# A change to a kernel

A Trainium2 kernel in raw Bass. Each change is traced through the code before it is run; then its result is given, and at the end why.

## The inputs

From the reference program:

~~~python
D_MODEL = 1024
BATCH = 1
SEQ = 512
DEPTH = 1
GDN_HEADS = 4
GDN_HEAD_DIM = 128
GDN_WIDTH = GDN_HEADS * GDN_HEAD_DIM
GDN_CONV = 4
GDN_CHUNK = 64
DIL_HEADS = 8
DIL_HEAD_DIM = 64
DIL_WIDTH = DIL_HEADS * DIL_HEAD_DIM
DIL_PATTERNS = ((128, 1), (512, 4), (2048, 16))
BAND_BLOCK = 128
MIX_WIDTH = GDN_WIDTH + DIL_WIDTH
IN_COLS = 3 * GDN_WIDTH + GDN_WIDTH + 2 * GDN_HEADS + 3 * DIL_WIDTH
D_FF = 2816
FFN_CONV = 3
EPS = 1e-6
DEPTH_2 = 2
GRID_W = 64
CTX_LEN = 256
EXPAND = 2
D_INNER = EXPAND * D_MODEL
HG_HEAD_DIM = 128
HG_HEADS = D_INNER // HG_HEAD_DIM
HG_STREAMS = 5
FT_GROUPS = 8
FT_GROUP_DIM = D_INNER // FT_GROUPS
CHUNK = 64
N_MIXERS = 2
N_HGRN = (DEPTH_2 + 1) // 2
N_FOURIER = DEPTH_2 // 2
_drawn_inputs = setup_inputs
def setup_inputs(seed=0):
    out = dict(first_inputs(seed))
    for name, value in second_inputs(seed + 1).items():
        if name != "x":
            out[name + "_2"] = value
    return out
def setup_inputs(seed=0):
    import zlib
    import numpy as np
    out = dict(_drawn_inputs(seed))
    spreads = {}
    factors = {'norm1_w': 3.5,
     'gdn_norm_w': 6.387,
     'norm2_w': 4.152,
     'final_norm_w': 2.822,
     'ctx_2': 8.0,
     'c_ctx_2': 8.0,
     'ada_b_2': 5.586,
     'norm_g_2': 3.419,
     'hg_lb_logits_2': 6.839,
     'hg_norm_g_2': 6.336}
    for name, (base, spread) in spreads.items():
        noise = np.random.default_rng([zlib.crc32(name.encode()), seed]).standard_normal(out[name].shape)
        drawn = base * np.exp(spread * noise) if base else spread * noise
        out[name] = __import__('jax').numpy.asarray(drawn.astype(out[name].dtype))
    for name, factor in factors.items():
        out[name] = (out[name] * factor).astype(out[name].dtype)
    return out
~~~

## The kernel

This version passes the check below. Parts that the changes do not touch are left out, as marked.

~~~python
from contextlib import ExitStack
import numpy as np
import concourse.bass as bass
from concourse import mybir
F32 = mybir.dt.float32
F32R = mybir.dt.float32r
U32 = mybir.dt.uint32
ALU = mybir.AluOpType
ACT = mybir.ActivationFunctionType
AX = mybir.AxisListType
P = 128
T = 512
# ... lines 13 to 23 left out
CT = 256
# ... lines 25 to 38 left out
NROWS = _at
NV = 3 * P
assert NROWS <= NV
BLOCKS = 12
SQ_ADDS = {1: 0, 2: 6, 3: 12, 5: 24, 6: 30}
SQ_SUMS = {1: 0, 2: 2, 3: 4, 5: 10, 6: 12}
def host_constants():
    i = np.arange(P)
    ident = np.eye(P)
    upper = (i[:, None] <= i[None, :]) * 1.0
    lev = []
    for h in [1, 2, 4, 8, 16, 32, 64]:
        same = (i[:, None] // (2 * h)) == (i[None, :] // (2 * h))
        first, second = (i // h) % 2 == 0, (i // h) % 2 == 1
        lev.append((same & first[:, None] & second[None, :]) * 1.0)
    cnt = []
    for dist in [3, 2, 1, 0]:
        d = i[:, None] - i[None, :] + dist * P
        cnt.append(((d >= 0) & (d <= 128)) * 1.0 + ((d >= 0) & (d % 4 == 0)) + ((d >= 0) & (d % 16 == 0)))
    cnt = np.concatenate(cnt, 1)
    neg = np.where(cnt > 0, 0.0, -1e30)
    cf = np.concatenate([ident, upper] + lev + [cnt, neg], 1).astype(np.float32)
    m = [np.eye(P)]
    for h in [1, 2, 4, 8, 16, 32, 64]:
        same = (i[:, None] // (2 * h)) == (i[None, :] // (2 * h))
        m.append(same & ((i[:, None] // h) % 2 != (i[None, :] // h) % 2))
    hm = np.stack(m, 1).astype(np.uint32)
    hc = np.stack([hm[i, :INNER, B * (i // B) + q] for q in range(B)], 2).astype(np.uint32)
    c = np.arange(GDIM)
    turn = 2 * np.pi * (np.outer(c, c) % GDIM) / GDIM
    dch = np.concatenate([np.cos(turn), np.sin(turn)], 1).astype(np.float32)
    t = np.arange(T)
    u = np.arange(T // 2 + 1)
    s = 1.0 / np.sqrt(T * GDIM)
    dtok = (s * np.concatenate([np.cos(2 * np.pi * (np.outer(t, u) % T) / T),
                                np.sin(2 * np.pi * (np.outer(t, u[1:-1]) % T) / T)], 1)).astype(np.float32)
    pick = np.zeros((P, 2), np.float32)
    pick[np.arange(4) * 32, 0] = pick[np.arange(4) * 32 + 1, 1] = 1.0
    return {"cf": cf, "hm": hm, "hc": hc, "dch": dch, "dtok": dtok, "pick": pick}
def make_units():
    units, tiles = [], []
    def add(w, rows, col, x, start=True, stop=True, ctx=False, back=0):
        if start:
            tiles.append([])
        tile = len(tiles) - 1 - back
        tiles[tile].append(sum(u["lin"] for u in units))
# ... lines 85 to 99 stand in the diff
        for s in range(5):
            add("hg_w_in", (0, 8), s * E_IN + hd * P, "h", ctx=s in (1, 2, 3))
    for n in range(EARLY):
        add("hg_w_out", (0, 8), n * P, "h", stop=False)
    for n in range(EARLY):
        add("hg_w_out", (8, 8), n * P, "g", start=False, back=EARLY - 1 - n)
    for n in range(EARLY, KT):
        add("hg_w_out", (0, 8), n * P, "h", stop=False)
        add("hg_w_out", (8, 8), n * P, "g", start=False)
    for half in range(2):
        for gi in range(4 * half, 4 * half + 4):
            for part in range(2):
                for c in range(2):
                    add("ft_w_in", (0, 8), part * E_IN + (2 * gi + c) * P, "f" if part == 0 else "h")
        for n in range(KT):
            add("ft_w_out", (8 * half, 8), n * P, "g")
    lin = 0
    seen = [0] * NST
    for n, u in enumerate(units):
        u["slot"], u["load"] = n % NST, n // NST
        if u["lin"]:
            u["lin_no"] = lin
            lin += 1
    return units, tiles
def view(ap, dims, off=0):
    return bass.AP(tensor=ap.tensor, offset=ap.offset + off, ap=[list(ap.ap[0])] + [list(x) for x in dims])
def build(nc, d, out, upto=99, debug=None):
    units, tiles = make_units()
    lin_units = [u for u in units if u["lin"]]
    n_lin = len(lin_units)
    ctx = ExitStack()
    with ctx:
        sems = {}
        def S(name):
            if name not in sems:
                sems[name] = ctx.enter_context(nc.semaphore("s_" + name))
            return sems[name]
        base = 16640
        assert nc.sbuf_base <= base
        def at(name, kib, shape, dt=F32):
            size = int(np.prod(shape[1:])) * 4
            assert base + kib * 1024 + size <= 229360, name
            return nc.alloc_sbuf_tensor_at(name, shape, dt, offset=int(base + kib * 1024))
# ... lines 143 to 151 left out
        V = at("V", 120, [P, NV])
# ... lines 153 to 165 left out
        raw = at("raw", A0 + 56, [P, 2, T + 8])
# ... lines 167 to 215 left out
        craw = at("craw", W0, [P, KT, CT])
        ctxtok = at("ctxtok", W0 + 8, [P, 2, D])
        dtok = at("dtok", A0, [P, TT, T])
        dch = at("dch", A0 + 8, [P, 2, 2 * GDIM])
        uT = at("uT", A0 + 12, [P, 2, T])
        zs = at("zs", A0 + 16, [P, 2, T])
        x2tok = at("x2tok", A0 + 20, [P, TT, D])
        zsg = at("zsg", A0 + 20, [P, 2, T])
        qsn = at("qsn", A0 + 24, [P, 2, T])
        yf = at("yf", A0 + 28, [P, 2, T])
        yg = at("yg", A0 + 32, [P, 2, T])
        ftmp = at("ftmp", A0 + 36, [P, 2, T])
        fh = at("fh", A0 + 42, [P, KT, T], F32R)
        fl = at("fl", A0 + 58, [P, KT, T], F32R)
        otok = at("otok", A0 + 42, [P, TT, D])
        xg = at("xg", A0 + 58, [P, KT, T])
        rscol = small[:, 240:244]
        sscol, r1col = small[:, 244:248], small[:, 192:196]
        bank = [ctx.enter_context(nc.psum_tensor(f"bank{i}", [P, 512], F32)) for i in range(8)]
        mcol = bank[7][:, 2 * P:2 * P + 96]
        def vcol(name, i=0):
            c = ROWS[name][0] + i
            return V[:, c:c + 1]
        def head_square(h):
            return (sq, hf)[h // 2][:, h % 2, :]
        halfeps = small[:, 0:1]
        eps2 = small[:, 3:4]
        pick = small[:, 1:3]
        ada = small[:, 32:128]
        lb, oml = small[:, 128:160], small[:, 160:192]
        acoef = small[:, 192:240]
        beta, ggc, gcc, egc, kec = (gs[:, 16 * i:16 * i + 16] for i in range(5))
        ab = gs[:, 80:96]
        t1, t2 = gs[:, 96:128], gs[:, 128:160]
        mx, nmx, den, rden = gs[:, 160:192], gs[:, 192:224], gs[:, 224:256], gs[:, 256:288]
        block = ctx.enter_context(nc.Block())
        def raw_view(u):
            return view(stage[:, u["slot"], 0, 0:1], [[2 * P, 4], [1, 2 * P]])
        def tile_last(t):
            return tiles[t][-1]
        def behind(t):
            return tiles[t][1:] if T_HO <= t < T_HO + EARLY else tiles[t]
        FIRST = {}
        for t_no in range(len(tiles)):
# ... lines 260 to 266 stand in the diff
        def high_no(l):
            return l + 1 - sum(w < l for w in whole_units)
        def whole(k):
            return hw[:, k, :]
        HF = {2: 0, 3: 1, 4: 2}
        ffn_tiles = []
        t_no = T_UP
        for r in ROUND:
            ffn_tiles.append((t_no, t_no + 2 * len(r)))
            t_no += 2 * len(r) + KT
        ft_tiles = [T_FT, T_FT + 16 + KT]
        def shift(l, s):
            return lambda k: ada[:, (24 * l + k) * 2 + s:(24 * l + k) * 2 + s + 1]
        def gate(l):
            return lambda k: ada[:, (24 * l + 16 + k) * 2:(24 * l + 16 + k) * 2 + 1]
        def coef(i):
            return lambda k: acoef[:, 8 * i + k:8 * i + k + 1]
        @block.sync
        def _(sp):
            for a in range(TT):
                sp.dma_start(xtok[:, a, :], d["x"][0, a * P:(a + 1) * P, :]).then_inc(S("x_in%d" % a), 16)
            sp.dma_start(ident[:], d["cf"][:, 0:P]).then_inc(S("ident_in"), 16)
            weights = {"w_in": d["w_in"][0], "w_out": d["w_out"][0], "w_up": d["w_up"][0], "w_down": d["w_down"][0],
                       "hg_w_in": d["hg_w_in_2"][0], "hg_w_out": d["hg_w_out_2"][0],
                       "ft_w_in": d["ft_w_in_2"][0], "ft_w_out": d["ft_w_out_2"][0]}
            def load(u):
                k0, nk = u["rows"]
                if u["w"] == "ada_w":
                    sp.dma_start(raw_view(u), d["ada_w_2"][u["layer"]][k0 * P:(k0 + nk) * P, u["col"]:u["col"] + 2 * P].rearrange(
                        "(k p) c -> p k c", p=P)).then_inc(S(f"stage_in{u['slot']}"), 16)
                    return
                w = weights[u["w"]]
                sp.dma_start(stage[:, u["slot"], 0:nk, :],
                             w[k0 * P:(k0 + nk) * P, u["col"]:u["col"] + P].rearrange("(k p) c -> p k c", p=P)
                             ).then_inc(S(f"stage_in{u['slot']}"), 16)
            for u in units[:NST]:
                load(u)
            sp.dma_start(cst[:, 0:P], d["cf"][:, P:2 * P]).then_inc(S("cst_in"), 16)
            sp.dma_start(gmask[:], d["hm"][:, 1:8, :]).then_inc(S("cst_in"), 16)
            sp.dma_start(dcnt[:], d["cf"][:, 9 * P:13 * P]).then_inc(S("cst_in"), 16)
            sp.dma_start(dneg[:], d["cf"][:, 13 * P:17 * P]).then_inc(S("cst_in"), 16)
            sp.dma_start(pick, d["pick"]).then_inc(S("cst_in"), 16)
            sp.dma_start(t1[0:1, 0:4], d["a_log"]).then_inc(S("cst_in"), 16)
            sp.dma_start(t1[0:1, 4:8], d["dt_bias"]).then_inc(S("cst_in"), 16)
            sp.dma_start(w8[:], d["w_in"][0, :, O_BA:O_BA + 8].rearrange("(k p) c -> p k c", p=P)).then_inc(S("cst_in"), 16)
            for u in units[NST:]:
                sp.wait_ge(S(f"stage_free{u['slot']}"), u["load"])
                if u["lin"] and u["tile"] == T_UP and u["start"]:
                    sp.wait_ge(S("pv_done"), DH_N // 2)
                    sp.dma_start(ctxtok[:], d["ctx_2"][0].rearrange("(a p) c -> p a c", p=P)).then_inc(S("late_in"), 16)
                if u["lin"] and u["tile"] == T_HG and u["start"]:
                    sp.wait_ge(S("flo"), FT)
                    sp.dma_start(hmask[:], d["hc"]).then_inc(S("late_in"), 16)
                if u["lin"] and u["tile"] == T_HO + 4 and u["start"]:
                    sp.wait_ge(S("y_lo"), HG)
                    sp.dma_start(dtok[:], d["dtok"].rearrange("(a p) c -> p a c", p=P)).then_inc(S("late_in"), 16)
                    sp.dma_start(dch[:], d["dch"].rearrange("(a p) c -> p a c", p=P)).then_inc(S("late_in"), 16)
                load(u)
            for a in (0, 2, 1, 3):
                if a < 2:
                    sp.wait_ge(S("x_final"), KT + 2 + a)
                else:
                    sp.wait_ge(S("out_ready"), KT + a - 2)
                sp.dma_start(out[0, a * P:(a + 1) * P, :], otok[:, a, :]).then_inc(S("stored"), 16)
            sp.wait_ge(S("stored"), 64)
        class Own:
            def __init__(self, eng, chain):
                self.eng, self.chain, self.n, self.past = eng, chain, {}, []
            def __call__(self, ins, name=None, value=None):
                name = name or self.chain
                self.n[name] = value or self.n.get(name, 0) + 1
                ins.then_inc(S(name), 1)
                self.past = self.past[-3:] + [(name, self.n[name])]
            def settle(self, back=0):
                name, value = self.past[-1 - back]
                self.eng.wait_ge(S(name), value)
        def evac_name(t):
            return f"evac{t % NLIN}"
        @block.tensor
        def _(pe):
            pos = [0]
            def unit(u, first_x=None, between=iter(()), ks=None, slots=(1, 5)):
                slot, nk = u["slot"], u["rows"][1]
                if not u["lin"]:
# ... lines 351 to 356 stand in the diff
                    w = raw_view(u)
                    for k in range(4):
                        mm = pe.matmul(bank[7][32 * k:32 * k + 32, 0:2 * P], silp[:, 4 * kh + k, :], w[:, k, :],
                                       start=(kh == 0), stop=(kh == 1))
                    mm.then_inc(S(f"stage_free{slot}"), 1)
                    return
                l, t = u["lin_no"], u["tile"]
                xh, xl = {"h": (hh, hl), "g": (gh, gl), "f": (fh, fl)}[u["x"]]
                pe.wait_ge(S(f"stage_free{slot}"), u["load"] + 1)
                if u["start"] and t >= NLIN:
                    pe.wait_ge(S(evac_name(t)), t // NLIN)
                s = l % NSPLIT
                ks = ks or list(range(nk))
                for k in ks:
                    if callable(first_x):
                        first_x(u, k)
                    elif first_x:
                        pe.wait_ge(S(first_x[0]), first_x[1] + k + 1)
                    a, b = u["start"] and k == ks[0], u["stop"] and k == ks[-1]
                    pe.matmul(bank[t % NLIN][:], wh[:, s, k, :], xh[:, k, :], start=a, stop=False)
                    pe.matmul(bank[t % NLIN][:], wh[:, s, k, :], xl[:, k, :], start=False, stop=False)
                    mm = pe.matmul(bank[t % NLIN][:], wl[:, s, k, :], xh[:, k, :], start=False, stop=b)
                    if k in slots:
                        next(between, None)
                if u["ctx"]:
                    next(between, None)
                    ci = 3 * ((t - T_HG) // 5) + (t - T_HG) % 5 - 1
                    half = [0, CT, 0][ci % 3]
                    if ci == 0:
                        pe.wait_ge(S("ada1"), 1)
                    if ci:
                        pe.wait_ge(S("cevac"), ci)
                    for k in range(nk):
                        a, b = k == 0, k == nk - 1
                        o = bank[7][:, half:half + CT]
                        pe.matmul(o, wh[:, s, k, :], ch[:, k, :], start=a, stop=False)
                        pe.matmul(o, wh[:, s, k, :], cl[:, k, :], start=False, stop=False)
                        mm = pe.matmul(o, wl[:, s, k, :], ch[:, k, :], start=False, stop=b)
                mm.then_inc(S("unit_done"), 1)
            def mod_columns(j):
                pe.wait_ge(S("mod_ev"), j + 1)
                for i in range(2):
                    c = 2 * P + 2 * (2 * j + i)
                    mm = pe.matmul(bank[7][:, c:c + 2], modrow[:, j % 2, i * P:(i + 1) * P], pick, start=True, stop=True)
                mm.then_inc(S("mod_mm"), 1)
            def whole_tile(t):
                u = units[pos[0]]
# ... lines 404 to 411 left out
            def units_to(tile, first_x=None, between=iter(())):
                while True:
                    u = units[pos[0]]
# ... lines 415 to 443 left out
            def first_products(k):
                u = units[0]
# ... lines 446 to 456 left out
            for a in range(3):
                n = min(P, NROWS - a * P)
                mm = pe.transpose(bank[4][:, a * P:a * P + n], rowsT[0:n, a, :], ident[0:n, 0:n])
            mm.then_inc(S("rows_T"), 1)
# ... lines 461 to 539 left out
            def modulation(step):
                if step - 1 in MOD_STEP:
                    mod_columns(MOD_STEP[step - 1])
                if step in MOD_STEP:
                    for _ in range(2):
                        unit(units[pos[0]])
# ... lines 546 to 637 left out
                if c < TT - 1:
                    for h in range(4):
                        mm = pe.matmul(bank[5][:, h * P:(h + 1) * P], G["kend"][:, h, :], G["u"][:, h, :], start=True, stop=True)
                    mm.then_inc(S("ds"), 1)
                if c < TT - 1:
                    scores(n + 1)
                modulation(n)
            attention_tail(32)
            modulation(32)
            weigh(3)
            assert units[pos[0]]["lin"]
            for h in range(4):
                pe.wait_ge(S("l2_sq"), 9 + h)
                pe.matmul(bank[3 + h][:], ones[:], head_square(h), start=True, stop=True).then_inc(S("l2_sum"), 1)
            first = units[pos[0]:pos[0] + 2]
            pe.wait_ge(S("ob_lo"), 4)
            for u in first:
                assert u["w"] == "w_out"
                w, o = u["lin_no"] % NSPLIT, bank[u["tile"] % NLIN]
                pe.wait_ge(S(f"stage_free{u['slot']}"), u["load"] + 1)
                pe.wait_ge(S(evac_name(u["tile"])), u["tile"] // NLIN)
                for k in range(4, KT):
                    pe.matmul(o[:], wh[:, w, k, :], gh[:, k, :], start=(k == 4), stop=False)
                    pe.matmul(o[:], wh[:, w, k, :], gl[:, k, :], start=False, stop=False)
                    pe.matmul(o[:], wl[:, w, k, :], gh[:, k, :], start=False, stop=False)
            for k in range(4):
                pe.wait_ge(S("oa_lo"), k + 1)
                for u in first:
                    w, o = u["lin_no"] % NSPLIT, bank[u["tile"] % NLIN]
                    pe.matmul(o[:], wh[:, w, k, :], gh[:, k, :], start=False, stop=False)
                    pe.matmul(o[:], wh[:, w, k, :], gl[:, k, :], start=False, stop=False)
                    mm = pe.matmul(o[:], wl[:, w, k, :], gh[:, k, :], start=False, stop=(k == 3))
                    if k == 3:
                        mm.then_inc(S("unit_done"), 1)
            pos[0] += 2
            for n in range(2, KT):
                units_to(T_OUT + n)
            for part in range(2):
                sum_of(1, part)
            pairs = 0
            for r, (t0, t1_) in enumerate(ffn_tiles):
                for j in range(len(ROUND[r])):
                    if r == 0 and j == 0:
# ... lines 681 to 686 stand in the diff
                            pe.wait_ge(S("late_in"), 16)
                        if j >= 2:
                            pe.wait_ge(S("cx_ev"), j - 1)
                        for a in range(2):
                            mm = pe.transpose(bank[4 + j % 2][:, a * P:(a + 1) * P], ctxtok[:, a, j * P:(j + 1) * P], ident[:])
                        mm.then_inc(S("cx_T"), 1)
                if r < 2:
                    units_to(t1_, ("flo", pairs))
                    if r == 1:
                        for part in range(2):
                            sum_of(2, part, CT)
                    units_to(t1_ + KT - 1)
                else:
                    for n in range(KT):
                        units_to(t1_ + n, ("flo", pairs) if n == 0 else None)
                    double_sum()
                pairs += len(ROUND[r])
            def turn_values(h):
                tv = T_HG + 5 * h + 3
                pe.wait_ge(S(evac_name(tv)), tv // NLIN + 1)
                if h:
                    pe.wait_ge(S("osq"), h)
                    pe.wait_ge(S("y_pre"), h)
                for a in range(TT):
                    mm = pe.transpose(bank[6][:, a * P:(a + 1) * P], vT[:, a * P:(a + 1) * P], ident[:])
                mm.then_inc(S("b6"), 1)
                if h:
                    pe.wait_ge(S("st_ev"), 2 * h)
                pe.wait_ge(S("kq_rdy"), h + 1)
                for a in range(4):
                    mm = pe.transpose(bank[5][:, a * P:(a + 1) * P], kcx[:, a // 2, (a % 2) * P:(a % 2 + 1) * P], ident[:])
                mm.then_inc(S("b6"), 1)
                for a in range(2):
                    mm = pe.transpose(bank[4][:, a * P:(a + 1) * P], vcT[:, 0, a * P:(a + 1) * P], ident[:])
                mm.then_inc(S("b6"), 1)
            def context_state(h):
                pe.wait_ge(S("b6e"), 4 * h + 3)
                for dr in range(2):
                    for a in range(2):
                        mm = pe.matmul(bank[6][:, dr * P:(dr + 1) * P], ctok[:, 0, (2 * dr + a) * P:(2 * dr + a + 1) * P],
                                       st2[:, CT + a * P:CT + (a + 1) * P], start=(a == 0), stop=(a == 1))
                mm.then_inc(S("b6"), 1)
            def level(h, li):
# ... lines 730 to 814 left out
            for h in range(HG + 1):
# ... lines 816 to 825 left out
                else:
                    next(steps, None)
                    for n in range(EARLY):
                        unit(units[pos[0]], heads_in if n == 0 else None, steps, slots=range(KT))
# ... lines 830 to 840 left out
            for n in range(KT):
                t = T_HO + n
                for _ in range(1 if n < EARLY else 2):
                    unit(units[pos[0]], heads_in if n == 0 else None)
# ... lines 845 to 901 left out
            assert pos[0] == len(units)
# ... lines 903 to 910 left out
        def _(act):
            do = Own(act, "act_chain")
            A = nc.scalar
            def high(l):
                if l >= n_lin or l in whole_units:
                    return
                u = lin_units[l]
                act.wait_ge(S(f"stage_in{u['slot']}"), 16 * (u["load"] + 1))
                if l >= NSPLIT:
                    act.wait_ge(S("unit_done"), l - NSPLIT + 1)
                nk = u["rows"][1]
                do(A.activation(wh[:, l % NSPLIT, 0:nk, :], stage[:, u["slot"], 0:nk, :], ACT.Copy), "hi_ready")
            def highs_behind(t):
                for l in behind(t):
                    if l + NSPLIT < tiles[T_OUT][0] or l >= tiles[T_OUT][0]:
                        high(l + NSPLIT)
# ... lines 927 to 964 left out
                    act.wait_ge(S("l2_sum"), n + 1)
                    if n >= 2:
                        act.wait_ge(S("l2_done"), n - 1)
                    do(A.activation(hf[:, n % 2, :], bank[4 + n % 2][:], ACT.Ln, scale=eps_scale, bias=halfeps), "l2_ln")
                between()
                for n in (i, i + 1):
                    act.wait_ge(S("l2_ln"), n + 1)
                    do(A.activation(hf[:, n % 2, :], hf[:, n % 2, :], ACT.Exp, scale=-0.5), "l2_rs")
            def col_square(i, src):
                if i >= 2:
                    act.wait_ge(S("l2_sum"), i - 1)
                do(A.activation(sq[:, i % 2, :], src, ACT.Square), "l2_sq")
            def mod_rows(j):
                u = raw_last[j]
                act.wait_ge(S(f"stage_free{u['slot']}"), u["load"] + 1)
                if j >= 2:
                    act.wait_ge(S("mod_mm"), j - 1)
                do(A.activation(modrow[:, j % 2, :], bank[7][:, 0:2 * P], ACT.Copy), "mod_ev")
            def rows_in(name, src):
                r0, n = ROWS[name]
                done = 0
                while done < n:
                    a = r0 + done
                    k = min(n - done, P - a % P)
                    act.dma_start(rowsT[a % P:a % P + k, a // P, :], src[done:done + k, :]).then_inc(S("rows_in"), 16)
                    rows_in.count += 16
                    done += k
            rows_in.count = 0
            rows_in("norm1", d["norm1_w"].rearrange("a (k p) -> (a k) p", p=P))
            rows_in("norm2", d["norm2_w"].rearrange("a (k p) -> (a k) p", p=P))
            rows_in("final1", d["final_norm_w"].rearrange("(k p) -> k p", p=P))
            rows_in("conv", d["conv_qkv_w"].rearrange("a i (k p) -> (a i k) p", p=P))
            rows_in("gdn_norm", d["gdn_norm_w"])
            rows_in("hg_norm", d["hg_norm_g_2"])
            rows_in("norm_g", d["norm_g_2"].rearrange("a (k p) -> (a k) p", p=P))
            rows_in("final_g", d["final_g_2"].rearrange("(k p) -> k p", p=P))
            lbl = d["hg_lb_logits_2"].rearrange("l s (k p) -> l (s k) p", p=P)
            rows_in("lb0", lbl[0])
            rows_in("lb1", lbl[1])
            rows_in("ada_b", d["ada_b_2"].rearrange("a (k p) -> (a k) p", p=P))
            rows_in("c", d["c_2"].rearrange("a (k p) -> (a k) p", p=P))
            rows_in("c_ctx", d["c_ctx_2"].rearrange("(k p) -> k p", p=P))
            rows_in("ffn_conv", d["ffn_conv_w"].rearrange("a i (k p) -> (a i k) p", p=P))
# ... lines 1008 to 1016 stand in the diff
            do(A.activation(r1col, r1col, ACT.Exp, scale=-0.5), "rs_ready")
# ... lines 1018 to 1023 stand in the diff
                if k in (3, 7):
                    high(1 if k == 3 else 2)
            act.wait_ge(S("set_dve"), 5)
            do(A.activation(lb, lb, ACT.Exp))
            do(A.activation(oml, oml, ACT.Exp), "lb_exp")
            def silu_conv(t):
                act.wait_ge(S("conv_done"), t + 1)
                do(A.activation(qkv[:, t, :], hf[:, t % 2, :], ACT.Silu), "silu_done")
            act.wait_ge(S("set_dve"), 3)
            do(A.activation(silp[:, :, 0], V[:, ROWS["c"][0]:ROWS["c"][0] + 8], ACT.Silu), "silc_ready")
            do(A.activation(silp[:, :, 1], V[:, ROWS["c_ctx"][0]:ROWS["c_ctx"][0] + 8], ACT.Silu), "silc_ready")
            def square_pair(i, last):
                if i < last:
                    for n in (i, i + 1):
                        col_square(n, qkv[:, n, :])
            for t in range(28):
                finish_tile(t)
                if t < 12:
                    if t == 0:
                        act.wait_ge(S("set_dve"), 6)
                    if t >= 2:
                        act.wait_ge(S("conv_done"), t - 1)
                    evac(t, A.activation(raw[:, t % 2, 3:3 + T], bank[t % NLIN][:], ACT.Copy))
                elif t < 16:
                    evac(t, A.activation(zT[:, t - 12, :], bank[t % NLIN][:], ACT.Silu))
                else:
                    evac(t, A.activation(bqkv[:, t - 16, :], bank[t % NLIN][:], ACT.Copy))
                if 1 <= t <= 12:
                    silu_conv(t - 1)
                if t == 15:
                    act.wait_ge(S("silu_done"), 12)
                    square_pair(0, 8)
                if t in range(16, 24, 2):
                    col_roots(t - 16, 1.0, lambda: square_pair(t - 14, 8))
                if t == 14:
                    act.wait_ge(S("cst_in"), 8 * 16)
                    do(A.activation(w8h[:], w8[:], ACT.Copy), "gate_act")
                if t == 23:
                    act.wait_ge(S("gate_pe"), 1)
                    do(A.activation(rs[0:8, :], bank[3][0:8, :], ACT.Copy), "gate_act")
                if t == 24:
                    act.wait_ge(S("gate_pe"), 2)
                    b3 = bank[3][:, 0:32].rearrange("p (a c) -> p a c", c=8)
# ... lines 1067 to 1102 left out
            def modulated(n):
                if n in MOD_STEP:
                    mod_rows(MOD_STEP[n])
# ... lines 1106 to 1122 left out
                    attention_tail(8 * c + l)
                    weights(8 * c + l)
                    modulated(8 * c + l)
                act.wait_ge(S("uw"), c + 1)
                do(A.activation(G["u"][:], heads4(bank[6]), ACT.Copy))
                do(A.activation(G["wkT"][:], heads4(bank[5]), ACT.Copy), "uwe")
                attention_tail(8 * c + 7)
                weights(8 * c + 7)
                act.wait_ge(S("o"), c + 1)
                do(A.activation(oT[:, :, tok], heads4(bank[4]), ACT.Copy), "o_ev")
                if c == TT - 1:
                    do.settle()
                    for h in range(4):
                        do(A.activation(head_square(h), oT[:, h, :], ACT.Square), "l2_sq")
                modulated(8 * c + 7)
            attention_tail(32)
            pair_high(3)
            high(tiles[T_OUT][0])
            for h in range(4):
                act.wait_ge(S("l2_sum"), 9 + h)
                do(A.activation(head_square(h), bank[3 + h][:], ACT.Ln, scale=1.0 / P, bias=halfeps), "l2_ln")
            high(tiles[T_OUT][0] + 1)
            for h in range(4):
                act.wait_ge(S("l2_ln"), 9 + h)
                do(A.activation(head_square(h), head_square(h), ACT.Exp, scale=-0.5), "l2_rs")
            high(tiles[T_OUT][0] + 2)
            for h in range(4):
                act.wait_ge(S("oa"), h + 1)
                do(A.activation(gh[:, h, :], oT[:, h, :], ACT.Copy), "oa_hi")
            residual_tiles(T_OUT, 1)
            root(rs, bank[3], value=SQ_SUMS[2])
            for k in range(KT):
                act.wait_ge(S("x_whole"), k + 1)
                do(A.activation(hh[:, k, :], whole(k), ACT.Copy), "hh_ready")
            highs_behind(T_OUT + KT - 1)
            p = 0
            for r, (t0, t1_) in enumerate(ffn_tiles):
                for j in range(len(ROUND[r])):
                    for half in range(2):
                        t = t0 + 2 * j + half
                        finish_tile(t)
                        if p == 0:
                            act.wait_ge(S("fraw_zero"), 1)
# ... lines 1166 to 1171 stand in the diff
                    do(A.activation(gh[:, j, :], facc[:, 2 * (p % 2) + 1, :], ACT.Copy), "fhi")
                    p += 1
                    if r == 1:
                        act.wait_ge(S("cx_T"), j + 1)
                        do(A.activation(craw[:, j, :], bank[4 + j % 2][:, 0:CT], ACT.Copy), "cx_ev")
                        square_of(2, j, craw[:, j, :], "cx_ev", j + 1, CT)
                if r == 2:
                    residual_tiles(t1_, 3)
                    break
                for n in range(KT):
                    finish_tile(t1_ + n)
                    if r == 1 and n == 0:
                        root(rs, bank[3], CT, value=SQ_SUMS[3])
                    if r == 1:
                        split_high(2, ch, CT, shift(0, 1), n)
            root(rs2, bank[4], value=SQ_SUMS[5] - 2, bias=eps2)
            for k in range(KT):
                act.wait_ge(S("hf_ready"), KT * HF[3] + k + 1)
                do(A.activation(whole(k), whole(k), ACT.Identity, bias=shift(0, 0)(k)), "x_whole")
            highs_behind(T_HG - 1)
            for k in range(KT):
                act.wait_ge(S("x_whole"), KT + k + 1)
                do(A.activation(hh[:, k, :], whole(k), ACT.Copy), "hh_ready")
            root(rs, bank[3], value=SQ_SUMS[5])
            def aux_early(g):
                act.wait_ge(S("b6"), 4 * g + 1)
                do(A.activation(vt[:], bank[6][:], ACT.Copy), "b6e")
                act.wait_ge(S("b6"), 4 * g + 2)
                do(A.activation(ctok[:, 0, :], bank[5][:], ACT.Copy), "b6e")
                act.wait_ge(S("b6"), 4 * g + 3)
                do(A.activation(st2[:, CT:2 * CT], bank[4][:, 0:CT], ACT.Copy), "b6e")
            def aux_states(g):
                act.wait_ge(S("b6"), 4 * g + 4)
                do(A.activation(view(ST[:, 0, 0, 0:1], [[7 * P, 2], [1, P]]), bank[6][:, 0:CT].rearrange("p (d c) -> p d c", c=P),
                                ACT.Copy), "b6e")
            def place_keys(g, dr):
                act.wait_ge(S("lv_mm"), STEPS * g + 9 + dr)
                do(A.activation(KC[:, dr, 0:3 * P], bank[5 - dr][:, 0:3 * P], ACT.Copy), "ke_ev")
            def place_scores(g):
                act.wait_ge(S("lv_mm"), STEPS * g + 8)
                if g:
                    act.wait_ge(S("o_mm"), g)
                do(A.activation(MT[:], bank[4][:].rearrange("p (a c) -> p a c", c=P), ACT.Copy), "mt_ev")
# ... lines 1215 to 1235 left out
            for h in range(HG + 1):
# ... lines 1237 to 1272 left out
                if h == HG:
                    for l in range(tiles[T_HO][0], tiles[T_HO][0] + EARLY):
                        high(l + NSPLIT)
# ... lines 1276 to 1358 left out
        def _(dve):
# ... lines 1360 to 1428 left out
            dve.wait_ge(S("V_ready"), 1)
# ... lines 1430 to 1435 left out
            L0 = V[:, ROWS["lb0"][0]:ROWS["lb0"][0] + 32]
            L1 = V[:, ROWS["lb1"][0]:ROWS["lb1"][0] + 32]
# ... lines 1438 to 1451 left out
            do(X.memset(raw[:, :, 0:3], 0.0), "set_dve")
            for t in range(12):
# ... lines 1454 to 1460 left out
                a, r = hf[:, t % 2, :], raw[:, t % 2, :]
# ... lines 1462 to 1556 left out
                for l in range(1, 7):
                    attention_tail(8 * c + l)
                    front(8 * c + l)
                    mask = view(gmask[:, l, :], [[0, 4], [1, P]])
                    if l < 6:
                        dve.wait_ge(S("XA"), 5 * c + l)
                        do(X.copy_predicated(G["xx"][:], mask, b4), "xx_upd")
                    dve.wait_ge(S("XX"), 6 * c + l)
                    if l < 6:
                        do(X.copy_predicated(G["xt"][:], mask, b5), "x_upd")
                    else:
                        do(X.tensor_copy(G["xt"][0:64, :, 64:P], b5[0:64, :, 64:P]), "x_upd")
                attention_tail(8 * c + 7)
                front(8 * c + 7)
                dve.wait_ge(S("uwe"), c + 1)
                if c:
                    dve.wait_ge(S("PS"), c)
                    do(X.tensor_tensor(G["u"][:], G["u"][:], bank[3][:].rearrange("p (h c) -> p h c", c=P), ALU.subtract), "u")
                else:
                    do(X.tensor_copy(small[:, 250:251], small[:, 0:1]), "u")
                if c < TT - 1:
                    dve.wait_ge(S("ds"), c + 1)
                    if c == 0:
                        do(X.tensor_copy(G["st"][:], b5), "st_upd")
                    else:
                        for h in range(4):
                            do(X.scalar_tensor_tensor(G["st"][:, h, :], G["st"][:, h, :], G["eg"][:, h, P - 1:P],
                                                      bank[5][:, h * P:(h + 1) * P], ALU.mult, ALU.add),
                               "st_upd" if h == 3 else None)
            attention_tail(32)
            pair_low(3)
            for l in range(tiles[T_OUT][0], tiles[T_OUT][0] + 2):
                weight_low(l)
            def delta_low(h):
                dve.wait_ge(S("oa_hi"), h + 1)
                do(X.tensor_tensor(gl[:, h, :], oT[:, h, :], gh[:, h, :].bitcast(F32), ALU.subtract), "oa_lo")
            for i in range(8, 12):
                h = i - 8
                dve.wait_ge(S("l2_rs"), i + 1)
                do(X.scalar_tensor_tensor(oT[:, h, :], oT[:, h, :], vcol("gdn_norm"), head_square(h), ALU.mult, ALU.mult), "l2_done")
                do.settle()
                do(X.tensor_tensor(oT[:, h, :], oT[:, h, :], zT[:, h, :], ALU.mult), "oa")
                if h:
                    delta_low(h - 1)
# ... lines 1601 to 1607 stand in the diff
            def coefficients(i, l, s):
                g0 = ROWS["norm_g"][0] + 8 * l
                do(X.scalar_tensor_tensor(acoef[:, 8 * i:8 * i + 8], view(ada, [[2, 8]], (24 * l + 8) * 2 + s), 1.0, V[:, g0:g0 + 8],
                                          ALU.add, ALU.mult))
            coefficients(0, 0, 0)
            coefficients(1, 0, 1)
            do.settle(1)
            do(X.tensor_tensor(acoef[:, 24:32], acoef[:, 0:8], V[:, ROWS["final1"][0]:ROWS["final1"][0] + KT], ALU.mult))
            do(X.memset(epsones[:], EPS))
            do(X.memset(eps2, EPS * EPS))
            do(X.memset(fraw[:, :, 0:2], 0.0), "fraw_zero")
            for n in range(KT):
                residual(T_OUT + n, n)
                running(1, n)
                if n < KT - 1:
                    weights_behind(T_OUT + n)
            dve.wait_ge(S("rs_ready"), 2)
            whole_norm(T_UP, lambda k: vcol("norm2", k), rs, "x_whole", 1)
            weights_behind(T_OUT + KT - 1)
            p = 0
            for r, (t0, t1_) in enumerate(ffn_tiles):
                for j in range(len(ROUND[r])):
                    for half in range(2):
                        t = t0 + 2 * j + half
                        jj = ROUND[r][j] + half * FT
                        weights_behind(t)
                        dve.wait_ge(S(evac_name(t)), t // NLIN + 1)
                        i = 2 * (p % 2) + half
                        a, w = facc[:, i, :], fraw[:, i, :]
                        do(X.tensor_scalar(a, w[:, 0:T], vcol("ffn_conv", jj), None, ALU.mult))
                        for k in range(1, 3):
                            do.settle()
                            do(X.scalar_tensor_tensor(a, w[:, k:k + T], vcol("ffn_conv", 2 * FT * k + jj), a, ALU.mult, ALU.add),
                               "fconv" if k == 2 else None)
                    dve.wait_ge(S("fsilu"), p + 1)
                    do.settle()
                    do(X.tensor_tensor(a, a, fg[:, p % 2, :], ALU.mult), "fprod")
                    dve.wait_ge(S("fhi"), p + 1)
                    do(X.tensor_tensor(gl[:, j, :], a, gh[:, j, :].bitcast(F32), ALU.subtract), "flo")
                    p += 1
                    if r == 1:
                        running(2, j - 1, CT)
                for n in range(KT):
# ... lines 1651 to 1672 left out
            dve.wait_ge(S("mod_mm"), 2 * BLOCKS)
            do(X.tensor_tensor(ada[:, 48:96:2], mcol[:, 48:96:2], V[:, bias + 24:bias + 48], ALU.add), "ada1")
# ... lines 1675 to 1916 left out
~~~

## The check

Each version is built for the chip and then run in the instruction-level simulator with its race detector on. The run must end, and the outputs must be finite and agree with the reference within bounds. A version can fail by a data race, a semaphore race, a deadlock, NaN or inf, wrong values, a read of memory that it has not written, or a refusal by the build. The simulator fills memory that was never written with NaN and refuses most reads of bytes that still belong to an earlier tile.

## Change 1, to the kernel above

~~~diff
--- before.py
+++ after.py
@@ -85,15 +85,19 @@
         units.append(dict(w=w, rows=rows, col=col, x=x, start=start, stop=stop, lin=True, tile=tile, ctx=ctx))
     raws = [dict(w="ada_w", layer=l, rows=(4 * kh, 4), col=j * 2 * P, lin=False, raw=(l * BLOCKS + j) * 2 + kh)
             for l in range(2) for j in range(BLOCKS) for kh in range(2)]
+    late = raws[24:]
     for t in range(28):
         add("w_in", (0, 8), t * P if t < 16 else O_B + (t - 16) * P, "h")
-    units.extend(raws)
+    units.extend(raws[:24])
     for n in range(KT):
         add("w_out", (0, 8), n * P, "g")
     for r in ROUND:
         for j in r:
             for half in range(2):
                 add("w_up", (0, 8), half * FF + j * P, "h")
+                if half == 0 and j:
+                    units.extend(late[:2])
+                    late = late[2:]
         for n in range(KT):
             add("w_down", (r[0], len(r)), n * P, "g")
     for hd in range(HG):
@@ -260,7 +264,7 @@
             u = lin_units[tiles[t_no][0]]
             FIRST.setdefault(u["w"], t_no)
         T_OUT, T_UP, T_HG, T_HO, T_FT = FIRST["w_out"], FIRST["w_up"], FIRST["hg_w_in"], FIRST["hg_w_out"], FIRST["ft_w_in"]
-        MOD_STEP = {1 + (4 * j) // 3: j for j in range(2 * BLOCKS)}
+        MOD_STEP = {2 + (8 * j) // 3: j for j in range(BLOCKS)}
         raw_last = {u["raw"] // 2: u for u in units if not u["lin"]}
         WHOLE = {t: i for i, t in enumerate((T_UP, T_HG))}
         whole_units = [tiles[t][0] for t in WHOLE]
@@ -351,6 +355,8 @@
                     j, kh = u["raw"] // 2, u["raw"] % 2
                     if u["raw"] == 0:
                         pe.wait_ge(S("silc_ready"), 2)
+                    if u["raw"] == 24:
+                        pe.wait_ge(S("ada0"), 1)
                     pe.wait_ge(S(f"stage_in{slot}"), 16 * (u["load"] + 1))
                     if kh == 0 and j:
                         pe.wait_ge(S("mod_ev"), j)
@@ -681,6 +687,8 @@
                         whole_tile(t0)
                     else:
                         units_to(t0 + 2 * j)
+                    if 2 <= pairs + j <= BLOCKS + 1:
+                        mod_columns(BLOCKS + pairs + j - 2)
                     units_to(t0 + 2 * j + 1, ("h_ready", KT) if r == 0 and j == 0 else None)
                     if r == 1:
                         if j == 0:
@@ -1008,9 +1016,6 @@
             assert rows_in.count == ROWS_LOADED
             act.wait_ge(S("set_dve"), 2)
             do(A.activation(small[:, 252:253], halfeps, ACT.Ln))
-            act.wait_ge(S("rows_T"), 1)
-            do(A.activation(V[:, 0:NROWS], bank[4][:, 0:NROWS], ACT.Copy), "V_ready")
-            high(0)
             act.wait_ge(S("ss_ready"), TT)
             do(A.activation(r1col, sscol, ACT.Ln, scale=1.0 / D, bias=halfeps))
             do.settle()
@@ -1018,6 +1023,9 @@
             do.settle()
             for a in (2, 3):
                 do(A.activation(xn[:, a, :], xtok[:, a, :], ACT.Copy, scale=r1col[:, a:a + 1]), "xn_act")
+            act.wait_ge(S("rows_T"), 1)
+            do(A.activation(V[:, 0:NROWS], bank[4][:, 0:NROWS], ACT.Copy), "V_ready")
+            high(0)
             for k in range(KT):
                 act.wait_ge(S("xn_T"), k + 1)
                 do(A.activation(hh[:, k, :], bank[[3, 5, 6, 7][k % 4]][:], ACT.Copy, scale=vcol("norm1", k)), "hh_ready")
@@ -1166,6 +1174,8 @@
                         if p >= 2:
                             act.wait_ge(S("fconv"), 2 * p - 2)
                         evac(t, A.activation(fraw[:, 2 * (p % 2) + half, 2:2 + T], bank[t % NLIN][:], ACT.Copy))
+                    if 1 <= p <= BLOCKS:
+                        mod_rows(BLOCKS + p - 1)
                     act.wait_ge(S("fconv"), 2 * p + 1)
                     do(A.activation(fg[:, p % 2, :], facc[:, 2 * (p % 2), :], ACT.Silu), "fsilu")
                     act.wait_ge(S("fprod"), p + 1)
@@ -1601,7 +1611,7 @@
             delta_low(3)
             weight_low(tiles[T_OUT][0] + 2)
             bias = ROWS["ada_b"][0]
-            dve.wait_ge(S("mod_mm"), 2 * BLOCKS)
+            dve.wait_ge(S("mod_mm"), BLOCKS)
             do(X.tensor_tensor(ada[:, 0:48:2], mcol[:, 0:48:2], V[:, bias:bias + 24], ALU.add))
             do(X.tensor_tensor(ada[:, 1:32:2], mcol[:, 1:32:2], V[:, bias:bias + 16], ALU.add), "ada0")
             do.settle()
~~~

### Trace

1. Hunks, in order.
   - `make_units`: only `raws[:24]` stay after the 28 `w_in` tiles. The other 24 go in pairs between the two halves of an FFN pair.
   - `MOD_STEP`: 12 blocks instead of 24.
   - PE `unit`: raw 24 gains a wait on `ada0`.
   - PE FFN loop: gains `mod_columns` (bank 7, `modrow`, `mod_mm`).
   - ACT start: the bank 4 to `V` copy (`V_ready`) and `high(0)` move after the `xn_act` copies.
   - ACT FFN loop: gains `mod_rows` (bank 7, `modrow`, `mod_ev`).
   - DVE: `ada0` waits for `mod_mm` 12 instead of 24.

2. Late unit placement. `if half == 0 and j` skips j=0, and each later pair takes two raws while any remain. Twelve blocks therefore land in pairs 1 to 12, if `ROUND` runs in order (its lines are left out). Pair p carries block 11+p: pair 1 has raws 24 and 25, pair 12 has 46 and 47. `units_to` must step over units that are not `lin`; its body is left out, so no finding rests there.

3. `MOD_STEP`: j=0 gives 2, j=1 gives 4, j=2 gives 7, j=11 gives 2+29=31. The steps are distinct. Block 11's columns come at step 32, and `modulation(32)` is printed. `assert units[pos[0]]["lin"]` then meets the first `w_out` unit.

4. Could the late blocks deadlock PE and ACT?
   - Pair 1: PE runs half 0, raws 24 and 25, then half 1. Block 12's `mod_ev` wait is for 12, already reached in attention.
   - ACT evacuates both halves of pair 1, then runs `mod_rows(12)`, which waits for the raw's `stage_free` and `mod_mm` 11. Both are available.
   - Pair 2: after half 0, PE calls `mod_columns(12)`, which waits for `mod_ev` 13 from that copy. Raw 26 also waits for 13. ACT's `mod_rows(13)` then needs `mod_mm` 12.
   - Middle pair 7: `mod_columns(17)` precedes block 18, and `mod_rows(18)` needs `mod_mm` 17, which is from `mod_columns(16)` in pair 6.
   - Last: block 23 in pair 12, its columns in pair 13, reaching `mod_mm` 24 for `ada1`. No cycle appears in these lines.

5. Bank 7 conflicts? ACT's read of columns 0 to 255 waits for the raw's `stage_free`. PE's next bank 7 write waits for `mod_ev`, through either `mod_columns` or `kh == 0 and j`. DVE's early reads of `mcol` finish before `ada0`, and raw 24 waits for `ada0`. The two additions are issued in order, and the increment is on the second. DVE's later read waits for `mod_mm` 24, and the context matmuls wait for `ada1`. The `cx_T` transposes use banks 4 and 5. The bank 7 ordering closes.

6. `modrow` reuse: `mod_rows(14)` overwrites slot 0 only after `mod_mm` 13, which follows block 12's columns. The operands `silp` and `modrow` live longer than before, but their allocations are left out, so overlap with FFN storage cannot be checked here.

7. `stage_free` and `stage_in` follow slot and load, recalculated by `enumerate(units)`. A raw's matmul releases its slot only after its own `stage_in`, and SP issues the next load after `stage_free`. Each slot still has one release per load. The split weights use `lin_no`, which skips raws.

8. `ada0` at `mod_mm` 12 reads `mcol[:, 0:48:2]` and `mcol[:, 1:32:2]`. Blocks 0 to 11 write columns 0 to 47 of `mcol`. Enough is written, and `ada[:, 48:96:2]` is filled later at `ada1`.

9. The moved `V` copy. Its old successors on ACT were `high(0)`, the `ss_ready` wait, `r1col` Ln, `do.settle()`, Exp, another `do.settle()`, the `xn_act` copies, and then the `hh` copies with `scale=vcol("norm1", k)`. `V` was written before the settled Ln on ACT's FIFO, so the settled later instruction stood between the `V` write and the scale read. Which waits remain after the move?
   - `act.wait_ge(S("rows_T"), 1)` precedes the `V` write.
   - `high(0)` waits for `stage_in` of its slot, a DMA count. For l=0 there is no `unit_done` wait.
   - `act.wait_ge(S("xn_T"), k + 1)` precedes the read.
   No printed ACT line waits for `V_ready` or for the `hi_ready` of `high(0)` before k=0.

10. Does `xn_T` 1 carry the completion of `V` indirectly? The `xn` copies on ACT now precede the `V` write, so their completion says nothing about it. The printed transposes go to banks 3, 5, 6 and 7, not bank 4, so recycling bank 4 does not call for a wait on `V`. `rows_T` precedes the write as well. DVE's `V_ready` wait is printed, but its share of `xn` and PE's `xn_T` lines are left out; no printed line makes `xn_T` 1 follow `V_ready`.

11. Does queue order suffice? ACT is strict FIFO, but FIFO issue does not make an earlier write visible. The Trainium skill's VectorE page, on the drain, reports the matching hazard: without a semaphore, a ScalarE accumulator output used as the next op's `scale` is read stale. It adds that one intervening op removed the stale reading in that measurement, and `high(0)` is such an op here. That concerns values on the chip; it is not an ordering edge for the race detector. The kernel itself uses `do.settle()` between `r1col` Ln and Exp, and before `xn` reads `r1col` as a scale. The `V` read has lost its equivalent.

12. Other consumers of `V`: DVE waits for `V_ready`, and `silp` follows a `set_dve` wait. Bank 4 is still being read later than before; its next PE writer is left out. A `ss_ready` produced behind DVE's `V_ready` wait would deadlock, but that producer is also left out.

13. Weighing: the late modulation schedule closes in the printed lines. The first fault in program order is the k=0 `hh` copy reading `V` as its scale with no completion wait on the `V` write by the same engine. The forecast is a data race on `V`, tempered by the unprinted `xn_T` path, which could carry the missing order.

Verdict before the run: it fails with a data race (chance of passing: 27 in 100).

### Result

The version failed with a data race.

~~~text
RaceCondition: Single-core race (core 0)
READ(V_58) without proper synchronization with prior op WRITE(V_58) which is Activation instruction #22, but this READ is only synchronized with Activation instructions through #21.
Prior Instruction I-13738 : ACT Activation wait:S[s_rows_T]>=1 out=[dt.float32@V_58_set:[[384, 128], [1, 358]]] in=[dt.float32@bank4_set:[[512, 128], [1, 358]], 0, 1, 0] func=ActivationFunctionType.Copy  update:S[s_V_ready]++1
Current Instruction I-13742 : ACT Activation wait:S[s_xn_T]>=1 out=[dt.float32r@hh_53_set:[[4096, 128], [1, 512]]] in=[dt.float32@bank3_set:[[512, 128], [1, 512]], 0, dt.float32@V_58_set:[[384, 128], [1, 1]], 0] func=ActivationFunctionType.Copy  update:S[s_hh_ready]++1
~~~

## Trying a fix

Step 9 found this fault: `V_58` is `V`, Activation #22 is the moved copy of 358 columns (I-13738), and the read is the k=0 `scale=vcol("norm1", k)`, synchronized only through #21. ACT must wait for `V_ready` 1 before the loop; moving the copy back would undo the change.

~~~diff
--- before.py
+++ after.py
@@ -1027,4 +1027,5 @@
             do(A.activation(V[:, 0:NROWS], bank[4][:, 0:NROWS], ACT.Copy), "V_ready")
             high(0)
+            act.wait_ge(S("V_ready"), 1)
             for k in range(KT):
                 act.wait_ge(S("xn_T"), k + 1)
~~~

The wait counts the increment on the `V` copy itself, so all eight scale reads follow its completion. ACT issues that copy before the wait, so the wait adds no cycle, and the later `silp` reads follow it too. The remaining risk is a fault the first one hid: `silp` or `modrow` may share bytes with FFN storage, and `units_to` and the stage prefetch rest on left-out lines. The printed late schedule closes, so passing is more likely. Chance of passing: 70 in 100.

The patched version passed the check.

The run confirms that waiting for `V_ready` 1 closes the race; the patched version was not run on a chip. The patch cures the fault: the wait counts the copy's own completion, and the copy keeps its later place. It gives up only ACT starting the k=0 `hh` copy before that completion. "Moving the copy back would undo the change" is too broad: it would undo only that move and leave the late modulation schedule.

## Why change 1 failed

The rule comes from the message: a same-engine read of freshly written bytes needs a wait or an explicit drain that covers the write's completion, and queue order is not enough. Before the change, each `do.settle()` around the `r1col` Ln and Exp waited for a later ACT instruction, and that covered the `V` write as well.

Whether a chip would be harmed is unclear. The VectorE page measured a stale ScalarE accumulator output used as the next op's `scale`, but here `high(0)` and a semaphore wait intervene.

The trace in hindsight. The forecast was right. Step 9 decided it by listing the waits left between the `V` write and the k=0 read, and step 10 by asking what `xn_T` carries.

False in step 10: "The printed transposes go to banks 3, 5, 6 and 7". The `xn` transposes are left out; those banks come from ACT's read list.

False in step 11: "one intervening op removed the stale reading". The page says one intervening DVE op, and `high(0)` is an ACT op.

Steps 2, 6, 10 and 12 met left-out lines. The message settles step 10's doubt, since `xn_T` carries ACT's completion no further than the instruction before the write. It also settles step 12's feared `ss_ready` deadlock, since ACT got past that wait to the `hh` read. The patched version keeps the late modulation schedule and passed, so steps 2 to 8 hide no failure that this check detects.

To carry over. When a write is moved later on its engine, list the completion waits that used to stand between it and each same-engine reader, including a `scale` operand. Then check that a remaining wait covers the write itself and not merely the instruction before it.
